# A change to a kernel

A Trainium2 kernel in Tile. Each change is traced through the code before it is run; then its result is given, and at the end why.

## The inputs

From the reference program:

~~~python
D_MODEL = 1024
BATCH = 1
SEQ = 256
DEPTH = 2
MEM_LEN = 256
N_MIXERS = 4
GROUP_WIDTH = D_MODEL // 4
MIX_WIDTH = N_MIXERS * GROUP_WIDTH
HEAD_DIM = 64
N_HEADS_GROUP = GROUP_WIDTH // HEAD_DIM
NORM_EPS = 1e-6
CONV_WIDTH = 4
LRU_BLOCKS = N_HEADS_GROUP
LRU_C = 8.0
SB_QBLOCK = 128
SSM_HEADS = N_HEADS_GROUP
SSM_HEAD_DIM = HEAD_DIM
SSM_INNER = SSM_HEADS * SSM_HEAD_DIM
SSM_NGROUPS = 2
SSM_STATE = 128
SSM_CHUNK = 128
SSM_CONV_CH = SSM_INNER + 2 * SSM_NGROUPS * SSM_STATE
MOBA_BLOCK = 256
MOBA_TOPK = 3
MOBA_QCHUNK = 32
ROPE_THETA = 10000.0
XATTN_HEADS = 4
XATTN_HEAD_DIM = D_MODEL // XATTN_HEADS
MOE_GROUPS = 4
MOE_EXPERTS_PER_GROUP = 4
MOE_EXPERTS = MOE_GROUPS * MOE_EXPERTS_PER_GROUP
MOE_TOPK = 2
MOE_FF = D_MODEL // 4
IN_SPLITS = (GROUP_WIDTH, GROUP_WIDTH, 3 * GROUP_WIDTH, SSM_INNER, SSM_CONV_CH, SSM_HEADS, 3 * GROUP_WIDTH)
IN_WIDTH = sum(IN_SPLITS)
kernel_name = 'hybrid_hymba_rglru_sb_ssd_moba_hmoe'
~~~

The reference program's inputs, by name, type and shape:

~~~text
x: float32 [1, 256, 1024]
mem: float32 [1, 256, 1024]
mix_norm_g: float32 [2, 1024]
w_in: float32 [2, 1024, 3076]
lru_conv_w: float32 [2, 4, 256]
lru_conv_b: float32 [2, 256]
lru_wr: float32 [2, 4, 64, 64]
lru_br: float32 [2, 256]
lru_wi: float32 [2, 4, 64, 64]
lru_bi: float32 [2, 256]
lru_lambda: float32 [2, 256]
ssm_conv_w: float32 [2, 4, 768]
ssm_conv_b: float32 [2, 768]
ssm_dt_bias: float32 [2, 4]
ssm_a_log: float32 [2, 4]
ssm_d: float32 [2, 4]
group_norm_g: float32 [2, 1024]
w_out: float32 [2, 1024, 1024]
xattn_norm_g: float32 [2, 1024]
mem_norm_g: float32 [2, 1024]
xattn_wq: float32 [2, 1024, 1024]
xattn_wkv: float32 [2, 1024, 2048]
xattn_wo: float32 [2, 1024, 1024]
ffn_norm_g: float32 [2, 1024]
router_group_w: float32 [2, 1024, 4]
router_group_b: float32 [2, 4]
router_expert_w: float32 [2, 1024, 16]
router_expert_b: float32 [2, 16]
expert_w1: float32 [2, 16, 1024, 256]
expert_w3: float32 [2, 16, 1024, 256]
expert_w2: float32 [2, 16, 256, 1024]
final_norm_g: float32 [1024]
~~~

## The kernel

This version passes the check below. Parts that the changes do not touch are left out, as marked.

~~~python
import math
from contextlib import ExitStack
import numpy as np
import concourse.bass as bass
from concourse import mybir
F32 = mybir.dt.float32
F32R = mybir.dt.float32r
I32 = mybir.dt.int32
AF = mybir.ActivationFunctionType
ALU = mybir.AluOpType
AX = mybir.AxisListType
ET = mybir.EngineType
PS = bass.MemoryType.PSUM
P = 128
D = 1024
T = 256
DEPTH = 2
NK = D // P
EPS = 1e-6
NE = 16
CAP = 64
NPAIR = NE // 2
NAMES = (["xs", "B", "C", "z", "lx", "lg", "bq", "bk", "mq", "mk", "mv"] + [f"o{g}" for g in range(4)]
         + [f"k{h}" for h in range(4)] + [f"v{h}" for h in range(4)] + [f"q{h}" for h in range(4)] + [f"wo{h}" for h in range(4)]
         + [f"e{e}{c}" for e in range(NE) for c in "abc"])
CHUNK = {n: i for i, n in enumerate(NAMES)}
NCHUNK = len(NAMES)
NV = 260
HL = 3
PRM = {}
_o = 0
for _n, _w in (("g_mix", 8), ("g_x", 8), ("g_mem", 8), ("g_ffn", 8), ("g_grp", 8), ("lcw", 8), ("lcb", 2), ("lbr", 2),
               ("lbi", 2), ("lam", 2), ("scw", 24), ("scb", 6), ("dsk", 2), ("dtb", 4), ("alog", 4), ("rb", 20),
               ("wr", 256), ("wi", 256), ("wrt", 160)):
    PRM[_n] = (_o, _o + _w)
    _o += _w
NPRM = _o
CST = {}
_o = 0
for _n, _w in (("ident", 128), ("gt", 128), ("ge", 128), ("lt", 128), ("le", 128), ("ones", 128), ("rot", 128), ("cos", 256),
               ("sin", 256), ("neg", 128), ("iota", 64), ("rank", 4)):
    CST[_n] = (_o, _o + _w)
    _o += _w
NCST = _o
def constants():
    c = np.zeros((P, NCST), np.float32)
    def put(n, v):
        c[:, CST[n][0]:CST[n][1]] = v
    p, f = np.arange(P)[:, None], np.arange(P)[None, :]
    put("ident", p == f)
    put("gt", p > f)
    put("ge", p >= f)
    put("lt", p < f)
    put("le", p <= f)
    put("ones", 1.0)
    rot = np.zeros((P, P), np.float32)
    for b in range(0, P, 64):
        for i in range(32):
            rot[b + 32 + i, b + i] = -1.0
            rot[b + i, b + 32 + i] = 1.0
    put("rot", rot)
    half = 32
    inv = np.power(np.float32(10000.0), -np.arange(half, dtype=np.float32) / np.float32(half)).astype(np.float32)
    ang = (np.arange(T, dtype=np.float32)[:, None] * inv[None, :]).astype(np.float32)
    put("cos", np.tile(np.cos(ang).T, (4, 1)))
    put("sin", np.tile(np.sin(ang).T, (4, 1)))
    put("neg", np.where(f > p, np.float32(-1e30), np.float32(0)))
    put("iota", np.broadcast_to(np.arange(1, 65, dtype=np.float32), (P, 64)))
    put("rank", np.broadcast_to(np.arange(4, 0, -1, dtype=np.float32), (P, 4)))
    return c
def body(tc, nc, a, dbg=None):
    V, A, G, TE = nc.vector, nc.scalar, nc.gpsimd, nc.tensor
    dbg = dbg or (lambda *x: None)
    def fb(ap):
        return ap.bitcast(F32)
    with ExitStack() as es:
        def pool(name, **kw):
            return es.enter_context(tc.tile_pool(name=name, **kw))
        cp = pool("const", bufs=1)
        sp = pool("state", bufs=1)
# ... lines 81 to 83 left out
        tp = pool("opT", bufs=1)
        kp = pool("scr", bufs=1)
        sm = pool("small", bufs=2)
        pp = pool("psum", bufs=8, space=PS)
        def ps():
            return pp.tile([P, 512], F32, name="ps", tag="ps")
        cst = cp.tile([P, NCST], F32, name="cst")
        nc.scalar.dma_start(cst, a["cst"])
        def C(n):
            return cst[:, CST[n][0]:CST[n][1]]
        ident = C("ident")
        half2 = cp.tile([P, 2], F32, name="half2")
        G.memset(half2, -0.5)
        tiny = cp.tile([P, 1], F32, name="tiny")
        G.memset(tiny, 1e-36)
        cnt = cp.tile([P, DEPTH, NE], F32, name="cnt")
        def run(rounds, dq):
            x = sp.tile([P, 2, D], F32, name="x")
            dq.dma_start(x, a["x"].rearrange("(b p) d -> p b d", p=P))
            last = []
            def after(ins, to):
                tc.add_manual_dep(ins.ins, to.ins.name, mybir.DependencyInfo(mybir.DependencyClass.NoSync, mybir.DependencyReason.DATA),
                                  reason="pieces in order")
            def big(tag):
                return kp.tile([P, 2048], F32, name=tag, tag=tag)
            def t2():
                return kp.tile([P, 2, T], F32, name="t2", tag="t2", bufs=8)
            def t1(n=256):
                return kp.tile([P, n], F32, name="t1", tag="t1", bufs=4)
            def chunk(l, n, into=None):
                w = wp.tile([P, NK * NV], F32, name="w", tag="w") if into is None else into
                if n == "bv":
                    dq.dma_start(w, a["wv"][l])
                else:
                    w = w[:, 0:2048]
                    dq.dma_start(w, a["ws"][l * NCHUNK + CHUNK[n]])
                return w
            def power(ms):
                r = sm.tile([P, 2], F32, name="rstd")
                G.tensor_tensor(r, ms, half2, op=ALU.pow)
                return r
            def norm(src, xn):
                ss = sm.tile([P, 2], F32, name="ss")
                A.activation(xn[:, 0, :], src[:, 0, :], AF.Square, accum_out=ss[:, 0:1])
                V.scalar_tensor_tensor(xn[:, 1, :], src[:, 1, :], 1.0, src[:, 1, :], op0=ALU.mult, op1=ALU.mult,
                                       accum_out=ss[:, 1:2])
                V.tensor_scalar(ss, ss, 1.0 / D, EPS, op0=ALU.mult, op1=ALU.add)
                r = power(ss)
                A.activation(xn[:, 0, :], src[:, 0, :], AF.Copy, scale=r[:, 0:1])
                V.tensor_scalar(xn[:, 1, :], src[:, 1, :], r[:, 1:2], None, op0=ALU.mult)
                return r
            def rows2(tag):
                return big(tag).rearrange("p (b d) -> p b d", b=2)
            def transposed(xn):
                for kk in range(NK // 2):
                    t = ps().rearrange("p (a t) -> p a t", a=2)
                    for i in range(2):
                        for b in range(2):
                            k = 2 * kk + i
                            TE.transpose(t[:, i, b * P:(b + 1) * P], xn[:, b, k * P:(k + 1) * P], ident)
                    for i in range(2):
                        yield 2 * kk + i, t[:, i, :]
            def split(hi, lo, src, scale=None):
                if scale is None:
                    return A.activation(hi, src, AF.Copy), V.tensor_tensor(lo, src, fb(hi), op=ALU.subtract)
                return (A.activation(hi, src, AF.Copy, scale=scale),
                        V.scalar_tensor_tensor(lo, src, scale, fb(hi), op0=ALU.mult, op1=ALU.subtract))
            def normT(src, g, h, tag):
                xn = rows2(tag)
                norm(src, xn)
                for k, t in transposed(xn):
                    split(h[0][:, k, :], h[1][:, k, :], t, g[:, k:k + 1])
                return h
            def opT():
                return tp.tile([P, NK, T], F32R, name="th"), tp.tile([P, NK, T], F32R, name="tl")
            def parts():
                return yp.tile([P, 2, T], F32R, name="yh"), yp.tile([P, 2, T], F32R, name="yl")
            def wsplit(w):
                n = w.shape[-1]
                wh = hp.tile([P, 2 * NV], F32R, name="wh", tag="wh")[:, 0:n]
                wl = hp.tile([P, 2 * NV], F32R, name="wl", tag="wl")[:, 0:n]
                for ins in split(wh, wl, w):
                    if len(last) >= HL:
                        after(ins, last[-HL])
                return wh, wl
            def proj_fm(w, h):
                o = ps().rearrange("p (a t) -> p a t", a=2)
                for c in range(4):
                    wh, wl = wsplit(w[:, c * 512:(c + 1) * 512])
                    for k in range(2):
                        kk = 2 * c + k
                        for j in range(2):
                            f = slice(k * 256 + j * P, k * 256 + (j + 1) * P)
                            first = kk == 0 and j == 0
                            TE.matmul(o[:, j, :], wh[:, f], h[0][:, kk, :], start=first, stop=False, skip_group_check=True)
                            TE.matmul(o[:, j, :], wh[:, f], h[1][:, kk, :], start=False, stop=False, skip_group_check=True)
                            mm = TE.matmul(o[:, j, :], wl[:, f], h[0][:, kk, :], start=False, stop=kk == NK - 1, skip_group_check=True)
                    last.append(mm)
                return o
            def proj_tm(w, n, h):
                if n > 256:
                    o = [ps()[:, 0:n] for _ in range(2)]
                else:
                    bank = ps()
                    o = [bank[:, 0:n], bank[:, n:2 * n]]
                for c in range(4):
                    wh, wl = wsplit(w[:, 2 * c * n:2 * (c + 1) * n])
                    for k in range(2):
                        kk = 2 * c + k
                        f = slice(k * n, (k + 1) * n)
                        for b in range(2):
                            t = slice(b * P, (b + 1) * P)
                            first = kk == 0 and (b == 0 or n > 256)
                            TE.matmul(o[b], h[0][:, kk, t], wh[:, f], start=first, stop=False, skip_group_check=True)
                            TE.matmul(o[b], h[0][:, kk, t], wl[:, f], start=False, stop=False, skip_group_check=True)
                            mm = TE.matmul(o[b], h[1][:, kk, t], wh[:, f], start=False, stop=kk == NK - 1, skip_group_check=True)
                    last.append(mm)
                return o
            def proj_out(w, y, r=None):
                for n in range(2):
                    o = [ps(), ps()]
                    for k in range(2):
                        p = 2 * n + k
                        wh, wl = wsplit(w[:, p * 512:(p + 1) * 512])
                        for b in range(2):
                            t = slice(b * P, (b + 1) * P)
                            TE.matmul(o[b], y[0][:, k, t], wh, start=k == 0, stop=False)
                            TE.matmul(o[b], y[0][:, k, t], wl, start=False, stop=False)
                            mm = TE.matmul(o[b], y[1][:, k, t], wh, start=False, stop=k == 1)
                        last.append(mm)
                    for b in range(2):
                        s = x[:, b, n * 512:(n + 1) * 512]
                        if r is None:
                            V.tensor_tensor(s, s, o[b], op=ALU.add)
                        else:
                            V.scalar_tensor_tensor(s, o[b], r[:, b:b + 1], s, op0=ALU.mult, op1=ALU.add)
            def log1p(out, e, n, name):
                d = sm.tile([P, n], F32, name=name + "d")
                V.tensor_scalar(d, e, 2.0, None, op0=ALU.add)
                r = sm.tile([P, n], F32, name=name + "r")
                V.reciprocal(r, d)
                s = sm.tile([P, n], F32, name=name + "s")
                V.tensor_tensor(s, e, r, op=ALU.mult)
                q = sm.tile([P, n], F32, name=name + "q")
                V.tensor_tensor(q, s, s, op=ALU.mult)
                h = sm.tile([P, n], F32, name=name + "h")
                V.tensor_scalar(h, q, 1.0 / 17, None, op0=ALU.mult)
                for k in (15, 13, 11, 9, 7, 5, 3):
                    V.scalar_tensor_tensor(h, h, 1.0 / k, q, op0=ALU.add, op1=ALU.mult)
                V.scalar_tensor_tensor(h, h, 1.0, s, op0=ALU.add, op1=ALU.mult)
                V.tensor_scalar(out, h, 2.0, None, op0=ALU.mult)
            prms = {}
            def params(l):
                prm = cp.tile([P, NPRM], F32, name="prm", bufs=2)
                G.dma_start(prm, a["prm"][l])
                prms[l] = prm
            def par(l, n):
                return prms[l][:, PRM[n][0]:PRM[n][1]]
            mems = {}
            def memory(l):
                m = rows2("bv")
                G.dma_start(m, a["mem"].rearrange("(b p) d -> p b d", p=P))
                mT = sp.tile([P, NK, T], F32R, name="mTh"), sp.tile([P, NK, T], F32R, name="mTl")
                mems[l] = dict(mT=normT(m, par(l, "g_mem"), mT, "OT"))
                mems[l]["k"] = sp.tile([P, NK, T], F32, name="kT")
                mems[l]["v"] = sp.tile([P, 2, D], F32, name="vm")
            def memory_key(l, h):
                o = proj_fm(chunk(l, f"k{h}"), mems[l]["mT"])
                A.copy(mems[l]["k"][:, 2 * h:2 * h + 2, :], o)
            def memory_value(l, h):
                o = proj_tm(chunk(l, f"v{h}"), 256, mems[l]["mT"])
                for b in range(2):
                    A.copy(mems[l]["v"][:, b, h * 256:(h + 1) * 256], o[b])
            def rows(h):
                return slice(64 * (h % 2), 64 * (h % 2) + 64)
            def at(h):
                return 2 * (h % 2) + h // 2
            def mixers(l, fill):
                def pr(n):
                    return par(l, n)
                prm = prms[l]
                sw2 = sm.tile([P, 30], F32, name="sw2")
                V.tensor_scalar(sw2, prm[:, PRM["scw"][0]:PRM["scb"][1]], 0.5, None, op0=ALU.mult)
                lb2 = sm.tile([P, 4], F32, name="lb2")
                V.tensor_scalar(lb2, prm[:, PRM["lbr"][0]:PRM["lbi"][1]], 0.5, None, op0=ALU.mult)
                c4 = sm.tile([P, 2], F32, name="c4")
                e2 = sm.tile([P, 2], F32, name="e2")
                A.activation(e2, pr("lam"), AF.Abs)
                A.activation(e2, e2, AF.Exp, scale=-1.0)
                log1p(c4, e2, 2, "lp")
                V.scalar_tensor_tensor(c4, pr("lam"), 0.0, c4, op0=ALU.min, op1=ALU.subtract)
                V.tensor_scalar(c4, c4, 4.0, None, op0=ALU.mult)
                negA = sm.tile([P, 4], F32, name="negA")
                A.activation(negA, pr("alog"), AF.Exp)
                V.tensor_scalar(negA, negA, -1.0, None, op0=ALU.mult)
                h = normT(x, pr("g_mix"), opT(), "xn")
                def conv(dst, o, w, b):
                    V.tensor_scalar(dst, o, w[:, 3:4], b, op0=ALU.mult, op1=ALU.add)
                    for s in (1, 2, 3):
                        V.scalar_tensor_tensor(dst[:, s:], o[:, :T - s], w[:, 3 - s:4 - s], dst[:, s:], op0=ALU.mult, op1=ALU.add)
                def group(gi, yg):
                    sq = t2()
                    A.activation(sq, yg, AF.Square)
                    o = ps()
                    for b in range(2):
                        for j in range(2):
                            TE.matmul(o[:, b:b + 1], sq[:, j, b * P:(b + 1) * P], C("ones")[:, 0:1], start=j == 0, stop=j == 1)
                    ms = sm.tile([P, 2], F32, name="gms")
                    V.tensor_scalar(ms, o[:, 0:2], 1.0 / T, EPS, op0=ALU.mult, op1=ALU.add)
                    r = power(ms)
                    y = parts()
                    for j in range(2):
                        k = 2 * gi + j
                        split(y[0][:, j, :], y[1][:, j, :], yg[:, j, :], pr("g_grp")[:, k:k + 1])
                    return y, r
                if l == 0:
                    fill(2)
                bv = big("bv")
                vb = bv[:, 1024:1536].rearrange("p (b f) -> p b f", b=2)
                vd = bv[:, 1536:2048].rearrange("p (b f) -> p b f", b=2)
                o = proj_tm(chunk(l, "bv"), NV, h)
                v = sm.tile([P, 2, 4], F32, name="dtv")
                for b in range(2):
                    V.tensor_tensor(v[:, b, :], o[b][:, 256:260], pr("dtb"), op=ALU.add)
                    A.copy(vb[:, b, :], o[b][:, 0:256])
                vf = v.rearrange("p b h -> p (b h)")
                e8 = sm.tile([P, 8], F32, name="e8")
                A.activation(e8, vf, AF.Abs)
                A.activation(e8, e8, AF.Exp, scale=-1.0)
                dt = sm.tile([P, 8], F32, name="dt")
                log1p(dt, e8, 8, "dp")
                V.scalar_tensor_tensor(dt, vf, 0.0, dt, op0=ALU.max, op1=ALU.add)
                Ac = sm.tile([P, 2, 4], F32, name="Ac")
                V.tensor_tensor(Ac, dt.rearrange("p (b h) -> p b h", b=2), negA[:, None, :].to_broadcast([P, 2, 4]), op=ALU.mult)
                Acf = Ac.rearrange("p b h -> p (b h)")
                bg = big("S")
                xbc = bg[:, 0:1536].rearrange("p (i t) -> p i t", i=6)
                Xc = bg[:, 1536:2048].rearrange("p (b h d) -> p b h d", b=2, h=4)
                for c, n in enumerate(("xs", "B", "C")):
                    o = proj_fm(chunk(l, n), h)
                    for j in range(2):
                        i = 2 * c + j
                        conv(xbc[:, i, :], o[:, j, :], sw2[:, 4 * i:4 * i + 4], sw2[:, 24 + i:25 + i])
                    sl = slice(2 * c, 2 * c + 2)
                    th = t2()
                    A.activation(th, xbc[:, sl, :], AF.Tanh)
                    V.scalar_tensor_tensor(xbc[:, sl, :], th, 1.0, xbc[:, sl, :], op0=ALU.add, op1=ALU.mult)
                xs, Bf, Cf = xbc[:, 0:2, :], xbc[:, 2:4, :], xbc[:, 4:6, :]
                bg = big("qT")
                LA = bg[:, 0:1024].rearrange("p (i t) -> p i t", i=8)
                L = bg[:, 1024:2048].rearrange("p (b h t) -> p b h t", b=2, h=4)
                V.tensor_tensor(LA, C("gt")[:, None, :].to_broadcast([P, 8, P]), Acf[:, :, None].to_broadcast([P, 8, P]), op=ALU.mult)
                for b in range(2):
                    o = ps().rearrange("p (h t) -> p h t", h=4)
# ... lines 338 to 345 left out
                CB = bg[:, 512:1024].rearrange("p (h t) -> p h t", h=4)
# ... lines 347 to 388 left out
                    V.scalar_tensor_tensor(yc[:, j, :], xs[:, j, :], pr("dsk")[:, j:j + 1], o[:, j, :], op0=ALU.mult, op1=ALU.add)
# ... lines 390 to 399 left out
                for j in range(2):
                    conv(xc[:, j, :], o[:, j, :], pr("lcw")[:, 4 * j:4 * j + 4], pr("lcb")[:, j:j + 1])
                for gi, (wn, dst) in enumerate((("wr", tr), ("wi", ti))):
                    o = ps().rearrange("p (a t) -> p a t", a=2)
                    for j in range(2):
                        TE.matmul(o[:, j, :], pr(wn)[:, j * P:(j + 1) * P], xc[:, j, :], start=True, stop=True)
                    for j in range(2):
                        A.activation(dst[:, j, :], o[:, j, :], AF.Tanh, scale=0.5, bias=lb2[:, 2 * gi + j:2 * gi + j + 1])
                V.scalar_tensor_tensor(xc, ti, 1.0, xc, op0=ALU.add, op1=ALU.mult)
                for j in range(2):
                    V.tensor_scalar(tr[:, j, :], tr[:, j, :], 1.0, c4[:, j:j + 1], op0=ALU.add, op1=ALU.mult)
                og = proj_fm(chunk(l, "lg"), h)
                ge = t2()
                A.activation(ge, og, AF.Square)
                V.tensor_scalar(ge, ge, 0.044715, 1.0, op0=ALU.mult, op1=ALU.add)
                V.tensor_tensor(ge, ge, og, op=ALU.mult)
                A.activation(ge, ge, AF.Tanh, scale=math.sqrt(2.0 / math.pi))
                V.scalar_tensor_tensor(ge, ge, 1.0, og, op0=ALU.add, op1=ALU.mult)
                A.activation(av, tr, AF.Exp)
# ... lines 419 to 436 left out
                SEG = ((0, 0), (1, 1), (0, 1))
# ... lines 438 to 468 left out
                def pv(w, vt):
                    o = ps().rearrange("p (j t) -> p j t", j=2)
                    for hd in range(4):
                        q = rows(hd)
                        f = slice(64 * hd, 64 * hd + 64)
                        TE.matmul(o[q, hd // 2, 0:P], vt[:, 0, f], w[:, 0, at(hd), :], start=True, stop=True)
                        TE.matmul(o[q, hd // 2, P:], vt[:, 0, f], w[:, 2, at(hd), :], start=True, stop=False)
                        TE.matmul(o[q, hd // 2, P:], vt[:, 1, f], w[:, 1, at(hd), :], start=False, stop=True)
                    return o
# ... lines 478 to 513 left out
                nm = sm.tile([P, 8], F32, name="nm")
                V.tensor_reduce(nm[:, 0:4], s0, axis=AX.X, op=ALU.max, negate=True)
                V.tensor_reduce(nm[:, 4:8], s1, axis=AX.X, op=ALU.max, negate=True)
                su = sm.tile([P, 8], F32, name="su")
# ... lines 518 to 535 left out
                dbg(f"yd{l}", yd)
                proj_out(chunk(l, "o1"), *group(1, yb))
                fill(1)
                proj_out(chunk(l, "o3"), *group(3, yd))
                fill(3 if l == 0 else 1)
            def attend(l):
                kT, vm = mems[l]["k"], mems[l]["v"]
                h = normT(x, par(l, "g_x"), opT(), "xn")
                ys = []
                for hd in range(4):
                    qT = t2()
                    A.activation(qT, proj_fm(chunk(l, f"q{hd}"), h), AF.Copy, scale=1.0 / 16)
                    o = ps().rearrange("p (b t) -> p b t", b=2)
                    for b in range(2):
                        for c in range(2):
                            TE.matmul(o[:, b, :], qT[:, c, b * P:(b + 1) * P], kT[:, 2 * hd + c, :], start=c == 0, stop=c == 1)
                    nm = sm.tile([P, 2], F32, name="xnm")
                    V.tensor_reduce(nm, o, axis=AX.X, op=ALU.max, negate=True)
                    su = sm.tile([P, 2], F32, name="xsu")
                    p = t2()
                    for b in range(2):
                        A.activation(p[:, b, :], o[:, b, :], AF.Exp, bias=nm[:, b:b + 1], accum_out=su[:, b:b + 1])
                    V.reciprocal(su, su)
                    for b in range(2):
                        V.tensor_scalar(p[:, b, :], p[:, b, :], su[:, b:b + 1], None, op0=ALU.mult)
                    o = ps().rearrange("p (m t) -> p m t", m=2)
                    for mb in range(2):
                        for b in range(2):
                            TE.transpose(o[:, mb, b * P:(b + 1) * P], p[:, b, mb * P:(mb + 1) * P], ident)
                    pT = t2()
                    V.tensor_copy(pT, o)
                    o = ps().rearrange("p (c t) -> p c t", c=2)
                    for c in range(2):
                        for mb in range(2):
                            f = hd * 256 + c * P
                            TE.matmul(o[:, c, :], vm[:, mb, f:f + P], pT[:, mb, :], start=mb == 0, stop=mb == 1)
                    y = parts()
                    split(y[0], y[1], o)
                    ys.append(y)
                    if hd:
                        proj_out(chunk(l, f"wo{hd - 1}"), ys[hd - 1])
                proj_out(chunk(l, "wo3"), ys[3])
            def route(l):
# ... lines 579 to 592 left out
                lg = sm.tile([P, 2, 20], F32, name="lg")
                for b in range(2):
                    V.scalar_tensor_tensor(lg[:, b, :], o[:, b * 20:(b + 1) * 20], r[:, b:b + 1], par(l, "rb"), op0=ALU.mult, op1=ALU.add)
                dbg(f"lg{l}", lg)
                n4 = [0]
                def bc(t):
                    return t[:, :, :, None].to_broadcast([P, 2, t.shape[2], 4])
                def argmax(src, ng):
                    n4[0] += 1
                    nm = f"am{n4[0]}"
                    mx = sm.tile([P, 2, ng], F32, name=nm + "mx")
                    V.tensor_reduce(mx, src, axis=AX.X, op=ALU.max)
                    eq = sm.tile([P, 2, ng, 4], F32, name=nm + "eq")
                    V.tensor_tensor(eq, src, bc(mx), op=ALU.is_equal)
                    V.tensor_tensor(eq, eq, C("rank")[:, None, None, :].to_broadcast([P, 2, ng, 4]), op=ALU.mult)
                    km = sm.tile([P, 2, ng], F32, name=nm + "km")
                    V.tensor_reduce(km, eq, axis=AX.X, op=ALU.max)
                    V.tensor_tensor(eq, eq, bc(km), op=ALU.is_equal)
                    return eq, mx
# ... lines 612 to 614 left out
                le2 = sm.tile([P, 2, 4, 4], F32, name="le2")
# ... lines 616 to 619 left out
                asg = sm.tile([P, 2, NE], F32, name="asg")
# ... lines 621 to 627 left out
                pos = sm.tile([P, 2, NE], F32, name="pos")
                V.scalar_tensor_tensor(pos, o[:, :2 * NE].rearrange("p (b e) -> p b e", b=2), 1.0, asg, op0=ALU.add, op1=ALU.mult)
                nh = tp.tile([P, 2, D], F32R, name="nh", tag="th")
                nl = tp.tile([P, 2, D], F32R, name="nl", tag="tl")
                for b in range(2):
                    split(nh[:, b, :], nl[:, b, :], xn[:, b, :])
                dg = sm.tile([P, 2, 4], F32, name="dg")
                V.tensor_tensor(dg, lg[:, :, 0:4], mg.to_broadcast([P, 2, 4]), op=ALU.subtract)
                A.activation(dg, dg, AF.Exp)
                pg = sm.tile([P, 2, 1], F32, name="pg")
# ... lines 638 to 640 left out
                w1 = sm.tile([P, 2, 4], F32, name="w1")
# ... lines 642 to 650 left out
                cm = sm.tile([P, 2, NE, 2], F32R, name="cm")
# ... lines 652 to 659 left out
            def experts(l, rnd, extras, nh, nl, pos, cm):
                gf = par(l, "g_ffn")
                if rnd:
                    sh = sm.tile([P, 2, NE], F32, name="sh")
                    V.tensor_scalar(sh, pos, float(-CAP * rnd), None, op0=ALU.add)
                else:
                    sh = pos
                S, XT = [], []
                for qr in range(4):
                    s = yp.tile([P, 2, 4, CAP], F32R, name="S", tag=("yh", "yl")[qr % 2])
                    V.tensor_tensor(s, C("iota")[:, None, None, :].to_broadcast([P, 2, 4, CAP]),
                                    sh[:, :, 4 * qr:4 * qr + 4, None].to_broadcast([P, 2, 4, CAP]), op=ALU.is_equal)
                    s = s.rearrange("p b e c -> p b (e c)")
                    S.append(s)
                    Xa = big(("S", "OT", "xn", "qT")[qr]).rearrange("p (k s) -> p k s", k=NK)
                    for kk in range(NK // 2):
                        o = ps().rearrange("p (a t) -> p a t", a=2)
                        for i in range(2):
                            k = 2 * kk + i
                            for n, (b, src) in enumerate(((0, nh), (0, nl), (1, nh), (1, nl))):
                                TE.matmul(o[:, i, :], src[:, b, k * P:(k + 1) * P], s[:, b, :],
                                          start=n == 0 and i == 0, stop=n == 3, skip_group_check=True)
                        A.activation(Xa[:, 2 * kk, :], o[:, 0, :], AF.Copy, scale=gf[:, 2 * kk:2 * kk + 1])
                        V.tensor_scalar(Xa[:, 2 * kk + 1, :], o[:, 1, :], gf[:, 2 * kk + 1:2 * kk + 2], None, op0=ALU.mult)
                    XT.append(Xa)
                j = 0
                acc = [[ps() for _ in range(2)] for _ in range(2)]
                for q in range(NPAIR):
                    Xa, sq = XT[q // 2], S[q // 2]
                    f = (q % 2) * P
                    ws = [[], []]
                    for c in "abc":
                        for s in range(2):
                            u = j % (6 + len(extras)) - 6
                            ws[s].append(chunk(l, f"e{2 * q + s}{c}", big(extras[u]) if u >= 0 else None))
                            j += 1
                    o = ps()
                    for k in range(NK):
                        for s in range(2):
                            w = ws[s][k // 4][:, (k % 4) * 512:(k % 4 + 1) * 512]
                            TE.matmul(o[s * 64:(s + 1) * 64, :], Xa[:, k, f + s * 64:f + s * 64 + 64], w, start=k == 0, stop=k == NK - 1)
                    u = ps()
                    for b in range(2):
                        TE.transpose(u[:, b * P:(b + 1) * P], fb(sq[:, b, f:f + P]), ident)
                    OT = yp.tile([P, T], F32R, name="OT", tag="ot")
# ... lines 705 to 709 left out
                    cs = sm.tile([P, 1], F32, name="cs")
# ... lines 711 to 722 left out
                    for n in range(2):
# ... lines 724 to 729 left out
                        for b in range(2):
                            for src in (yh, yl):
                                mm = TE.matmul(acc[b][n], OT[:, b * P:(b + 1) * P], src,
                                               start=q == 0 and src is yh, stop=q == NPAIR - 1 and src is yl)
                        last.append(mm)
                for b in range(2):
                    for n in range(2):
                        s = x[:, b, n * 512:(n + 1) * 512]
                        V.tensor_tensor(s, s, acc[b][n], op=ALU.add)
            params(0)
            memory(0)
            kv = [(l, n, h) for l in range(DEPTH) for n in "kv" for h in range(4)]
            def fill(n):
                for _ in range(n):
                    l, n, h = kv.pop(0)
                    (memory_key if n == "k" else memory_value)(l, h)
            for l in range(DEPTH):
                mixers(l, fill)
                dbg(f"x1_{l}", x)
                attend(l)
                dbg(f"x2_{l}", x)
                nxt = l + 1 < DEPTH
                if nxt:
                    params(l + 1)
                    memory(l + 1)
                routed = route(l)
                if nxt:
                    fill(4)
                for rnd in range(rounds):
                    experts(l, rnd, ["bv"], *routed)
                dbg(f"x3_{l}", x)
            xn = rows2("xn")
            norm(x, xn)
            fg = sm.tile([P, NK], F32, name="fg")
            dq.dma_start(fg, a["fng"])
            dia = big("qT").rearrange("p (k f) -> p k f", k=16)[:, 0:NK, :]
            V.tensor_tensor(dia, ident[:, None, :].to_broadcast([P, NK, P]), fg[:, :, None].to_broadcast([P, NK, P]), op=ALU.mult)
            for n in range(2):
# ... lines 768 to 774 left out
        most = cp.tile([1, 1], F32, name="most")
        V.tensor_reduce(most, cnt[0:1].rearrange("p l e -> p (l e)"), axis=AX.X, op=ALU.max)
        over = cp.tile([1, 1], I32, name="over")
        V.tensor_scalar(over, most, float(CAP), None, op0=ALU.is_gt)
# ... lines 779 to 781 left out
def pack(inputs):
    def col(v):
        return v.reshape(-1, P).T
    def fm(w):
        return w.reshape(NK, P, -1).transpose(1, 0, 2).reshape(P, -1)
    def tm(w):
        return [w[c * 512:(c + 1) * 512].reshape(4, P, 512).transpose(1, 0, 2).reshape(P, 2048) for c in range(2)]
    def rows(w):
        return w.reshape(2, P, 2, 512).transpose(1, 2, 0, 3).reshape(P, 2048)
    f = {k: np.asarray(v) for k, v in inputs.items()}
    ws = np.empty((DEPTH * NCHUNK, P, 2048), np.float32)
    wv = np.empty((DEPTH, P, NK * NV), np.float32)
    prm = np.zeros((DEPTH, P, NPRM), np.float32)
    for l in range(DEPTH):
        w, kv = f["w_in"][l], f["xattn_wkv"][l]
        ch = {}
        for n, c in (("xs", 1536), ("B", 1792), ("C", 2048), ("z", 1280), ("lx", 0), ("lg", 256), ("bq", 512), ("bk", 768),
                     ("mq", 2308), ("mk", 2564), ("mv", 2820)):
            ch[n] = fm(w[:, c:c + 256])
        wv[l] = fm(np.concatenate([w[:, 1024:1280], w[:, 2304:2308]], axis=1))
        for h in range(4):
            c = slice(h * 256, (h + 1) * 256)
# ... lines 804 to 808 left out
        for e in range(NE):
            ch[f"e{e}a"], ch[f"e{e}b"] = tm(np.concatenate([f["expert_w1"][l, e], f["expert_w3"][l, e]], axis=1))
            ch[f"e{e}c"] = rows(f["expert_w2"][l, e])
        for n, c in ch.items():
            ws[l * NCHUNK + CHUNK[n]] = c
        def put(n, v):
            prm[l][:, PRM[n][0]:PRM[n][1]] = v
        put("g_mix", col(f["mix_norm_g"][l]))
        put("g_x", col(f["xattn_norm_g"][l]))
        put("g_mem", col(f["mem_norm_g"][l]))
        put("g_ffn", col(f["ffn_norm_g"][l]))
        put("g_grp", col(f["group_norm_g"][l]))
        put("lcw", f["lru_conv_w"][l].reshape(4, 2, P).transpose(2, 1, 0).reshape(P, 8))
        put("lcb", col(f["lru_conv_b"][l]))
        put("lbr", col(f["lru_br"][l]))
# ... lines 824 to 831 left out
        for n, k in (("wr", "lru_wr"), ("wi", "lru_wi")):
            bd = np.zeros((P, 2, P), np.float32)
            for h in range(4):
                s = slice(64 * (h % 2), 64 * (h % 2) + 64)
                bd[s, h // 2, s] = f[k][l, h]
            put(n, bd.reshape(P, 256))
        put("wrt", fm(np.concatenate([f["router_group_w"][l], f["router_expert_w"][l]], axis=1)))
    return {
        "x": f["x"].reshape(T, D), "mem": f["mem"].reshape(T, D), "ws": ws, "wv": wv, "prm": prm,
        "fng": col(f["final_norm_g"]), "cst": constants(),
    }
def kernel(**inputs):
    import concourse.bacc as bacc
    import concourse.tile as tile
    from concourse.bass_utils import run_bass_kernel_spmd
    nc = bacc.Bacc("TRN2", target_bir_lowering=False, num_devices=1)
    arrays, a = {}, {}
    for name, v in pack(inputs).items():
        arrays[f"in_{name}"] = np.ascontiguousarray(v)
        a[name] = nc.dram_tensor(f"in_{name}", v.shape, F32, kind="ExternalInput").ap()
    a["out"] = nc.dram_tensor("out_y", (T, D), F32, kind="ExternalOutput").ap()
    with tile.TileContext(nc) as tc:
        body(tc, nc, a)
    r = run_bass_kernel_spmd(nc, [arrays], core_ids=[0])
    return r.results[0]["out_y"].reshape(1, T, D)
~~~

## The check

Each version is built for the chip and then run in the instruction-level simulator with its race detector on. The run must end, and the outputs must be finite and agree with the reference within bounds. A version can fail by a data race, a semaphore race, a deadlock, NaN or inf, wrong values, a read of memory that it has not written, or a refusal by the build. The simulator fills memory that was never written with NaN and refuses most reads of bytes that still belong to an earlier tile. Tile gives a tile its slot at its first write; tiles of one tag take their slots in the order in which the code first writes them, while other ready work may be reordered; a deadlock over slots is found when the kernel is built.

## Change 1, to the kernel above

~~~diff
--- before.py
+++ after.py
@@ -30,11 +30,12 @@
 PRM = {}
 _o = 0
 for _n, _w in (("g_mix", 8), ("g_x", 8), ("g_mem", 8), ("g_ffn", 8), ("g_grp", 8), ("lcw", 8), ("lcb", 2), ("lbr", 2),
-               ("lbi", 2), ("lam", 2), ("scw", 24), ("scb", 6), ("dsk", 2), ("dtb", 4), ("alog", 4), ("rb", 20),
-               ("wr", 256), ("wi", 256), ("wrt", 160)):
+               ("lbi", 2), ("lam", 2), ("scw", 24), ("scb", 6), ("dsk", 2), ("dtb", 4), ("alog", 4), ("rb", 20)):
     PRM[_n] = (_o, _o + _w)
     _o += _w
 NPRM = _o
+PW = {"wr": (0, 256), "wi": (256, 512), "wrt": (512, 672)}
+NPW = 672
 CST = {}
 _o = 0
 for _n, _w in (("ident", 128), ("gt", 128), ("ge", 128), ("lt", 128), ("le", 128), ("ones", 128), ("rot", 128), ("cos", 256),
@@ -88,7 +89,6 @@
         def ps():
             return pp.tile([P, 512], F32, name="ps", tag="ps")
         cst = cp.tile([P, NCST], F32, name="cst")
-        nc.scalar.dma_start(cst, a["cst"])
         def C(n):
             return cst[:, CST[n][0]:CST[n][1]]
         ident = C("ident")
@@ -99,7 +99,10 @@
         cnt = cp.tile([P, DEPTH, NE], F32, name="cnt")
         def run(rounds, dq):
             x = sp.tile([P, 2, D], F32, name="x")
-            dq.dma_start(x, a["x"].rearrange("(b p) d -> p b d", p=P))
+            for b in range(2):
+                dq.dma_start(x[:, b, :], a["x"][b * P:(b + 1) * P, :])
+            if rounds == 1:
+                dq.dma_start(cst, a["cst"])
             last = []
             def after(ins, to):
                 tc.add_manual_dep(ins.ins, to.ins.name, mybir.DependencyInfo(mybir.DependencyClass.NoSync, mybir.DependencyReason.DATA),
@@ -232,25 +235,45 @@
                     V.scalar_tensor_tensor(h, h, 1.0 / k, q, op0=ALU.add, op1=ALU.mult)
                 V.scalar_tensor_tensor(h, h, 1.0, s, op0=ALU.add, op1=ALU.mult)
                 V.tensor_scalar(out, h, 2.0, None, op0=ALU.mult)
-            prms = {}
-            def params(l):
-                prm = cp.tile([P, NPRM], F32, name="prm", bufs=2)
-                G.dma_start(prm, a["prm"][l])
-                prms[l] = prm
+            prm = cp.tile([P, DEPTH, NPRM], F32, name="prm")
+            dq.dma_start(prm, a["prm"].rearrange("l p n -> p l n"))
+            pws = {}
+            def weights(l):
+                pws[l] = cp.tile([P, NPW], F32, name="pw")
+                dq.dma_start(pws[l], a["pw"][l])
             def par(l, n):
-                return prms[l][:, PRM[n][0]:PRM[n][1]]
+                if n in PW:
+                    return pws[l][:, PW[n][0]:PW[n][1]]
+                return prm[:, l, PRM[n][0]:PRM[n][1]]
+            sw2 = sm.tile([P, DEPTH, 30], F32, name="sw2")
+            V.tensor_scalar(sw2, prm[:, :, PRM["scw"][0]:PRM["scb"][1]], 0.5, None, op0=ALU.mult)
+            lb2 = sm.tile([P, DEPTH, 4], F32, name="lb2")
+            V.tensor_scalar(lb2, prm[:, :, PRM["lbr"][0]:PRM["lbi"][1]], 0.5, None, op0=ALU.mult)
+            lam = prm[:, :, PRM["lam"][0]:PRM["lam"][1]]
+            c4 = sm.tile([P, DEPTH, 2], F32, name="c4")
+            e2 = sm.tile([P, DEPTH, 2], F32, name="e2")
+            A.activation(e2, lam, AF.Abs)
+            A.activation(e2, e2, AF.Exp, scale=-1.0)
+            log1p(c4.rearrange("p l n -> p (l n)"), e2.rearrange("p l n -> p (l n)"), 2 * DEPTH, "lp")
+            V.scalar_tensor_tensor(c4, lam, 0.0, c4, op0=ALU.min, op1=ALU.subtract)
+            V.tensor_scalar(c4, c4, 4.0, None, op0=ALU.mult)
+            negA = sm.tile([P, DEPTH, 4], F32, name="negA")
+            A.activation(negA, prm[:, :, PRM["alog"][0]:PRM["alog"][1]], AF.Exp)
+            V.tensor_scalar(negA, negA, -1.0, None, op0=ALU.mult)
             mems = {}
             def memory(l):
-                m = rows2("bv")
-                G.dma_start(m, a["mem"].rearrange("(b p) d -> p b d", p=P))
+                m = rows2("xn")
+                dq.dma_start(m, a["mem"].rearrange("(b p) d -> p b d", p=P))
                 mT = sp.tile([P, NK, T], F32R, name="mTh"), sp.tile([P, NK, T], F32R, name="mTl")
                 mems[l] = dict(mT=normT(m, par(l, "g_mem"), mT, "OT"))
-                mems[l]["k"] = sp.tile([P, NK, T], F32, name="kT")
-                mems[l]["v"] = sp.tile([P, 2, D], F32, name="vm")
             def memory_key(l, h):
+                if h == 0:
+                    mems[l]["k"] = sp.tile([P, NK, T], F32, name="kT")
                 o = proj_fm(chunk(l, f"k{h}"), mems[l]["mT"])
                 A.copy(mems[l]["k"][:, 2 * h:2 * h + 2, :], o)
             def memory_value(l, h):
+                if h == 0:
+                    mems[l]["v"] = sp.tile([P, 2, D], F32, name="vm")
                 o = proj_tm(chunk(l, f"v{h}"), 256, mems[l]["mT"])
                 for b in range(2):
                     A.copy(mems[l]["v"][:, b, h * 256:(h + 1) * 256], o[b])
@@ -261,21 +284,6 @@
             def mixers(l, fill):
                 def pr(n):
                     return par(l, n)
-                prm = prms[l]
-                sw2 = sm.tile([P, 30], F32, name="sw2")
-                V.tensor_scalar(sw2, prm[:, PRM["scw"][0]:PRM["scb"][1]], 0.5, None, op0=ALU.mult)
-                lb2 = sm.tile([P, 4], F32, name="lb2")
-                V.tensor_scalar(lb2, prm[:, PRM["lbr"][0]:PRM["lbi"][1]], 0.5, None, op0=ALU.mult)
-                c4 = sm.tile([P, 2], F32, name="c4")
-                e2 = sm.tile([P, 2], F32, name="e2")
-                A.activation(e2, pr("lam"), AF.Abs)
-                A.activation(e2, e2, AF.Exp, scale=-1.0)
-                log1p(c4, e2, 2, "lp")
-                V.scalar_tensor_tensor(c4, pr("lam"), 0.0, c4, op0=ALU.min, op1=ALU.subtract)
-                V.tensor_scalar(c4, c4, 4.0, None, op0=ALU.mult)
-                negA = sm.tile([P, 4], F32, name="negA")
-                A.activation(negA, pr("alog"), AF.Exp)
-                V.tensor_scalar(negA, negA, -1.0, None, op0=ALU.mult)
                 h = normT(x, pr("g_mix"), opT(), "xn")
                 def conv(dst, o, w, b):
                     V.tensor_scalar(dst, o, w[:, 3:4], b, op0=ALU.mult, op1=ALU.add)
@@ -296,15 +304,13 @@
                         k = 2 * gi + j
                         split(y[0][:, j, :], y[1][:, j, :], yg[:, j, :], pr("g_grp")[:, k:k + 1])
                     return y, r
-                if l == 0:
-                    fill(2)
                 bv = big("bv")
                 vb = bv[:, 1024:1536].rearrange("p (b f) -> p b f", b=2)
                 vd = bv[:, 1536:2048].rearrange("p (b f) -> p b f", b=2)
                 o = proj_tm(chunk(l, "bv"), NV, h)
                 v = sm.tile([P, 2, 4], F32, name="dtv")
                 for b in range(2):
-                    V.tensor_tensor(v[:, b, :], o[b][:, 256:260], pr("dtb"), op=ALU.add)
+                    V.tensor_tensor(v[:, b, :], o[b][:, 256:260], par(l, "dtb"), op=ALU.add)
                     A.copy(vb[:, b, :], o[b][:, 0:256])
                 vf = v.rearrange("p b h -> p (b h)")
                 e8 = sm.tile([P, 8], F32, name="e8")
@@ -314,7 +320,7 @@
                 log1p(dt, e8, 8, "dp")
                 V.scalar_tensor_tensor(dt, vf, 0.0, dt, op0=ALU.max, op1=ALU.add)
                 Ac = sm.tile([P, 2, 4], F32, name="Ac")
-                V.tensor_tensor(Ac, dt.rearrange("p (b h) -> p b h", b=2), negA[:, None, :].to_broadcast([P, 2, 4]), op=ALU.mult)
+                V.tensor_tensor(Ac, dt.rearrange("p (b h) -> p b h", b=2), negA[:, l, None, :].to_broadcast([P, 2, 4]), op=ALU.mult)
                 Acf = Ac.rearrange("p b h -> p (b h)")
                 bg = big("S")
                 xbc = bg[:, 0:1536].rearrange("p (i t) -> p i t", i=6)
@@ -323,11 +329,13 @@
                     o = proj_fm(chunk(l, n), h)
                     for j in range(2):
                         i = 2 * c + j
-                        conv(xbc[:, i, :], o[:, j, :], sw2[:, 4 * i:4 * i + 4], sw2[:, 24 + i:25 + i])
+                        conv(xbc[:, i, :], o[:, j, :], sw2[:, l, 4 * i:4 * i + 4], sw2[:, l, 24 + i:25 + i])
                     sl = slice(2 * c, 2 * c + 2)
                     th = t2()
                     A.activation(th, xbc[:, sl, :], AF.Tanh)
                     V.scalar_tensor_tensor(xbc[:, sl, :], th, 1.0, xbc[:, sl, :], op0=ALU.add, op1=ALU.mult)
+                if l == 0:
+                    memory(0)
                 xs, Bf, Cf = xbc[:, 0:2, :], xbc[:, 2:4, :], xbc[:, 4:6, :]
                 bg = big("qT")
                 LA = bg[:, 0:1024].rearrange("p (i t) -> p i t", i=8)
@@ -404,10 +412,10 @@
                     for j in range(2):
                         TE.matmul(o[:, j, :], pr(wn)[:, j * P:(j + 1) * P], xc[:, j, :], start=True, stop=True)
                     for j in range(2):
-                        A.activation(dst[:, j, :], o[:, j, :], AF.Tanh, scale=0.5, bias=lb2[:, 2 * gi + j:2 * gi + j + 1])
+                        A.activation(dst[:, j, :], o[:, j, :], AF.Tanh, scale=0.5, bias=lb2[:, l, 2 * gi + j:2 * gi + j + 1])
                 V.scalar_tensor_tensor(xc, ti, 1.0, xc, op0=ALU.add, op1=ALU.mult)
                 for j in range(2):
-                    V.tensor_scalar(tr[:, j, :], tr[:, j, :], 1.0, c4[:, j:j + 1], op0=ALU.add, op1=ALU.mult)
+                    V.tensor_scalar(tr[:, j, :], tr[:, j, :], 1.0, c4[:, l, j:j + 1], op0=ALU.add, op1=ALU.mult)
                 og = proj_fm(chunk(l, "lg"), h)
                 ge = t2()
                 A.activation(ge, og, AF.Square)
@@ -537,7 +545,7 @@
                 proj_out(chunk(l, "o1"), *group(1, yb))
                 fill(1)
                 proj_out(chunk(l, "o3"), *group(3, yd))
-                fill(3 if l == 0 else 1)
+                fill(3 if l == 0 else 2)
             def attend(l):
                 kT, vm = mems[l]["k"], mems[l]["v"]
                 h = normT(x, par(l, "g_x"), opT(), "xn")
@@ -665,13 +673,13 @@
                 else:
                     sh = pos
                 S, XT = [], []
-                for qr in range(4):
+                def gather(qr):
                     s = yp.tile([P, 2, 4, CAP], F32R, name="S", tag=("yh", "yl")[qr % 2])
                     V.tensor_tensor(s, C("iota")[:, None, None, :].to_broadcast([P, 2, 4, CAP]),
                                     sh[:, :, 4 * qr:4 * qr + 4, None].to_broadcast([P, 2, 4, CAP]), op=ALU.is_equal)
                     s = s.rearrange("p b e c -> p b (e c)")
                     S.append(s)
-                    Xa = big(("S", "OT", "xn", "qT")[qr]).rearrange("p (k s) -> p k s", k=NK)
+                    Xa = big(("S", "OT")[qr % 2]).rearrange("p (k s) -> p k s", k=NK)
                     for kk in range(NK // 2):
                         o = ps().rearrange("p (a t) -> p a t", a=2)
                         for i in range(2):
@@ -682,6 +690,8 @@
                         A.activation(Xa[:, 2 * kk, :], o[:, 0, :], AF.Copy, scale=gf[:, 2 * kk:2 * kk + 1])
                         V.tensor_scalar(Xa[:, 2 * kk + 1, :], o[:, 1, :], gf[:, 2 * kk + 1:2 * kk + 2], None, op0=ALU.mult)
                     XT.append(Xa)
+                gather(0)
+                gather(1)
                 j = 0
                 acc = [[ps() for _ in range(2)] for _ in range(2)]
                 for q in range(NPAIR):
@@ -691,7 +701,8 @@
                     for c in "abc":
                         for s in range(2):
                             u = j % (6 + len(extras)) - 6
-                            ws[s].append(chunk(l, f"e{2 * q + s}{c}", big(extras[u]) if u >= 0 else None))
+                            into = extras[u][0].tile([P, 2048], F32, name=extras[u][1], tag=extras[u][1]) if u >= 0 else None
+                            ws[s].append(chunk(l, f"e{2 * q + s}{c}", into))
                             j += 1
                     o = ps()
                     for k in range(NK):
@@ -732,12 +743,13 @@
                                 mm = TE.matmul(acc[b][n], OT[:, b * P:(b + 1) * P], src,
                                                start=q == 0 and src is yh, stop=q == NPAIR - 1 and src is yl)
                         last.append(mm)
+                    if q % 2 and q < 5:
+                        gather(q // 2 + 2)
                 for b in range(2):
                     for n in range(2):
                         s = x[:, b, n * 512:(n + 1) * 512]
                         V.tensor_tensor(s, s, acc[b][n], op=ALU.add)
-            params(0)
-            memory(0)
+            weights(0)
             kv = [(l, n, h) for l in range(DEPTH) for n in "kv" for h in range(4)]
             def fill(n):
                 for _ in range(n):
@@ -750,13 +762,14 @@
                 dbg(f"x2_{l}", x)
                 nxt = l + 1 < DEPTH
                 if nxt:
-                    params(l + 1)
                     memory(l + 1)
                 routed = route(l)
                 if nxt:
-                    fill(4)
+                    fill(2)
                 for rnd in range(rounds):
-                    experts(l, rnd, ["bv"], *routed)
+                    experts(l, rnd, [(kp, "bv"), (kp, "qT"), (kp, "xn")] + [(sp, t) for t in (("vm",) if nxt else ("vm", "kT", "mTh", "mTl"))], *routed)
+                if nxt:
+                    weights(l + 1)
                 dbg(f"x3_{l}", x)
             xn = rows2("xn")
             norm(x, xn)
@@ -792,6 +805,7 @@
     ws = np.empty((DEPTH * NCHUNK, P, 2048), np.float32)
     wv = np.empty((DEPTH, P, NK * NV), np.float32)
     prm = np.zeros((DEPTH, P, NPRM), np.float32)
+    pw = np.zeros((DEPTH, P, NPW), np.float32)
     for l in range(DEPTH):
         w, kv = f["w_in"][l], f["xattn_wkv"][l]
         ch = {}
@@ -812,7 +826,10 @@
         for n, c in ch.items():
             ws[l * NCHUNK + CHUNK[n]] = c
         def put(n, v):
-            prm[l][:, PRM[n][0]:PRM[n][1]] = v
+            if n in PW:
+                pw[l][:, PW[n][0]:PW[n][1]] = v
+            else:
+                prm[l][:, PRM[n][0]:PRM[n][1]] = v
         put("g_mix", col(f["mix_norm_g"][l]))
         put("g_x", col(f["xattn_norm_g"][l]))
         put("g_mem", col(f["mem_norm_g"][l]))
@@ -837,7 +854,7 @@
             put(n, bd.reshape(P, 256))
         put("wrt", fm(np.concatenate([f["router_group_w"][l], f["router_expert_w"][l]], axis=1)))
     return {
-        "x": f["x"].reshape(T, D), "mem": f["mem"].reshape(T, D), "ws": ws, "wv": wv, "prm": prm,
+        "x": f["x"].reshape(T, D), "mem": f["mem"].reshape(T, D), "ws": ws, "wv": wv, "prm": prm, "pw": pw,
         "fng": col(f["final_norm_g"]), "cst": constants(),
     }
 def kernel(**inputs):
@@ -850,7 +867,7 @@
         arrays[f"in_{name}"] = np.ascontiguousarray(v)
         a[name] = nc.dram_tensor(f"in_{name}", v.shape, F32, kind="ExternalInput").ap()
     a["out"] = nc.dram_tensor("out_y", (T, D), F32, kind="ExternalOutput").ap()
-    with tile.TileContext(nc) as tc:
+    with tile.TileContext(nc, schedule_with_timeline_sim=True) as tc:
         body(tc, nc, a)
     r = run_bass_kernel_spmd(nc, [arrays], core_ids=[0])
     return r.results[0]["out_y"].reshape(1, T, D)
~~~

### Trace

1. The hunks, in order.
   - PRM loses `wr`, `wi` and `wrt`, which move to `PW` (672 columns).
   - The `cst` load moves into `run` under `rounds == 1`, and `x` is loaded in halves.
   - `prm` becomes one tile for both layers, `pw` one tile per layer. `sw2`, `lb2`, `c4` and `negA` are computed once with a layer axis.
   - `memory` stages through tag "xn" and uses `dq`. `kT` and `vm` are created at `h == 0`.
   - `mixers` drops its own parameter block and drops `fill(2)` for layer 0. `memory(0)` comes after the convolution loop.
   - The indexing gains `l`.
   - The last `fill` of `mixers` becomes `3 if l == 0 else 2`.
   - `gather` alternates tags "S" and "OT". The extras of `experts` name pool and tag, and include "vm" and, for the last layer, "kT", "mTh", "mTl".
   - The top level drops `params(l + 1)`, changes `fill(4)` to `fill(2)`, and loads `weights(l + 1)` after the experts.
   - `pack` splits `pw`, and the context gets a scheduler option.

2. Parameter columns. PRM without the three big entries sums to 8·5+8+2+2+2+2+24+6+2+4+4+20 = 116. `scw` and `scb` are adjacent, 30 columns, as are `lbr` and `lbi`, 4 columns. The destinations `[P, DEPTH, 30]` and `[P, DEPTH, 4]` match. `put` writes `pw` with the same ranges that `par` reads. Each layer's `wr`, `wi` and `wrt` therefore come from `pws[l]`. Closed.

3. Who writes `cst` before its readers? `dq.dma_start(cst, a["cst"])` precedes the first transpose inside `run(1, ...)`. A run with more rounds would depend on the first one; the call lines are left out. The first run is covered either way.

4. The small setup. `e2` is written by `A.activation(e2, lam, AF.Abs)`, and `log1p` runs on flattened 4-column views. `c4` is written by `log1p` before `V.scalar_tensor_tensor(c4, lam, 0.0, c4, ...)`. All operands are SBUF fp32. Space shrinks: `prm` was 2 × 1032 × 4 bytes or less, using the old sum 116 + 672 = 788 columns. That last number corrects the 1032: it was 2 × 788 × 4 = 6304 bytes. It is now 928 + 2688 = 3616 bytes.

5. `memory(0)` in the middle of `mixers(0)`. Is "xn" or "OT" still live? "xn" served `normT(x, pr("g_mix"), opT(), "xn")`, whose results lie in `th` and `tl`. The live big tiles are "bv" and "S". `m` takes "xn" and its normalised copy takes "OT", both free by then. Nothing there conflicts.

6. `gather` in the expert loop. At q = 0 and 1, `XT[0]` is read. After q = 1, `gather(2)` takes tag "S", whose earlier tile has no later reader. After q = 3, `gather(3)` takes "OT", last read at q = 3. At q = 5 the test `q < 5` stops it. q = 4, 5 read `XT[2]` and q = 6, 7 read `XT[3]`; all exist. PSUM holds 4 accumulator banks, leaving 4 of the 8 for the gathers. Some of the loop is left out, but the printed lines close this.

7. The fills. `kv` holds 16 entries: layer 0 keys 0–3, layer 0 values 0–3, then the same for layer 1. How many were popped before `attend(0)` in the passing version? Printed: 2 (`if l == 0: fill(2)`) + 1 + 3 = 6. `attend(0)` reads `vm` for heads 0–3, so 8 pops are needed. A ninth would call `memory_key(1, 0)` before `mems[1]` exists. Left-out lines of `mixers` therefore supply exactly 2 for layer 0. For layer 1: 4 + 1 + 1 = 6 printed, and 8 needed, so again 2. The two results agree.

8. Does any hunk touch those left-out fills? The offsets of the hunks run on without a gap. The hunk at 323 has offset 6 and adds 2 lines; the next ones, at 404 and 537, have offset 8. No added line elsewhere in `mixers` contains a fill. So the hidden count stays 2.

9. New count by hand. `mixers(0)`: 2 hidden + 1 + 3 = 6 pops, namely k0, k1, k2, k3, v0, v1. `attend(0)` then has `vm` created at v0, with columns 0–255 and 256–511 written for both `b`. Trip hd = 0 reads `f` = 0 and 128, written. Trip hd = 1 reads 256 and 384, written. Trip hd = 2 reads `vm[:, mb, 512:640]`, for which nothing has been written. `memory_value(0, 2)` is popped only by `fill(2)` after `route(0)`, later in the code than the read. No dependency that Tile adds can order a later writer before an earlier reader.

10. What do those bytes hold? `vm` is in pool `sp` under its own tag. In the first run, layer 0, this is the slot's first tile; the "vm" extra of `experts` comes later. The bytes are thus never-written memory, which the simulator fills with NaN. The matmul `TE.matmul(o[:, c, :], vm[:, mb, f:f + P], ...)` takes them as its stationary operand.

11. Could the build stop earlier? `memory(1)` creates new "mTh" and "mTl" tiles before `fill(2)` reads the layer 0 ones for v2 and v3. The new splits wait for those reads. The reads need a weight chunk, `wh` and `wl`, and one bank, none of which comes from the new tiles. The transposes ahead can hold 4 banks, leaving 4 to rotate. Later ready work may be reordered, so no certain cycle follows from the printed lines; a build-time deadlock stays possible.

12. Layer 1 for completeness. The next pops are v2 and v3 of layer 0, then 2 + 1 + 2 = 5 in `mixers(1)`: k0–k3 and v0. `attend(1)` would then read `vm` columns 256 onward unwritten by its own tile, in a slot that an expert weight used. It is the same fault, met later.

13. Weighing. The missing fills are certain on every schedule, and the first read is in `attend(0)` at hd = 2. The slot question of step 11 is only possible. The forecast is a read of never-written `vm` columns, which would also spread as NaN into `o` and `x` if the read itself is let through.

Verdict before the run: it reads memory that it has not written, or goes out of bounds (chance of passing: 4 in 100).

### Result

The version read memory that it had not written, or went out of bounds.

~~~text
RuntimeError: Attempt to read data for sbuf tensor vm_1881 (id: 268) accessed memory that's uninitialized
~~~

## Trying a fix

Steps 9 and 10 found it: `vm_1881`, named in the message, fits layer 0's `vm`, left without `v2` and `v3` by six pops. Likely two hidden fills per layer. Restore two pops behind `memory(0)`; step 12's layer 1 shortage, seven of eight, needs one more closing `fill`.

~~~diff
--- before.py
+++ after.py
@@ -337,4 +337,5 @@
                 if l == 0:
                     memory(0)
+                    fill(2)
                 xs, Bf, Cf = xbc[:, 0:2, :], xbc[:, 2:4, :], xbc[:, 4:6, :]
                 bg = big("qT")
@@ -546,5 +547,5 @@
                 fill(1)
                 proj_out(chunk(l, "o3"), *group(3, yd))
-                fill(3 if l == 0 else 2)
+                fill(3)
             def attend(l):
                 kT, vm = mems[l]["k"], mems[l]["v"]
~~~

Layer 0 pops 2 + 2 + 1 + 3 = 8 before `attend(0)`; layer 1 pops 2 + 2 + 1 + 3 = 8 before `attend(1)`, so all 16 entries are used. Layer 0's `mTh` and `mTl` also get their last reads before `memory(1)` renews them. No tag is added. The risks are a slot cycle from the new order, a miscounted hidden fill, or a fault behind the read in the reworked expert loop; the matching counts outweigh them. Chance of passing: 87 in 100.

The patched version passed the check.

The run confirms that layer 0's missing pops were the fault; the patched version was not run on a chip. It cures the fault. It gives up a little of the change: the closing `fill` no longer differs by layer, and two key projections stand right behind `memory(0)`. "seven of eight" counts pops after `attend(0)`, two of them still layer 0's in the failing version. The two hidden pops per layer are deduced, not read. No run tested layer 1's extra pop alone.

## Why change 1 failed

The rule, from the check: a version can fail by a read of memory that it has not written. A wait that Tile adds can only follow a writer that stands earlier in the code, and here the writer of the last `vm` columns stands behind `attend(0)`.

The passing kernel was protected by the leading `fill(2)` in layer 0 and by `fill(4)` after `route(l)` for layer 1. A chip would be harmed (not run): by the code, the matmul would multiply by whatever those bytes held.

The trace in hindsight. The forecast before the run was right, and step 9 decided it. Step 7 rests on left-out lines, but deduces the hidden pops from printed demand; step 8's offsets confirm that no hunk touched them. Step 6 claims that "the printed lines close this", though the `yp` pool line is omitted.

The message settles step 11 for the failing version: the build ended, so there was no slot deadlock. Step 12's second shortage was never reached by a run; the patched version lacks it. The NaN alternative in step 13 did not occur first.

To carry over. When a change removes or resizes calls that pop work from a shared queue, recount the pops before each consumer and check that the last slice it reads has been written by then.
